# A change to a kernel

A Trainium2 kernel in Tile. Each change is traced through the code before it is run; then its result is given, and at the end why.

## The inputs

From the reference program:

~~~python
D_MODEL = 2048
BATCH = 1
SEQ = 256
DEPTH = 1
CTX_LEN = 256
GRID_W = 64
HEAD_DIM = D_MODEL // 16
N_HEADS_A = 8
N_KV_A = 2
GQA_GROUP = N_HEADS_A // N_KV_A
WINDOW = 128
BLOCK = 128
N_HEADS_B = 8
NB_ROWS = 8
NB_COLS = 16
D_FF = ((8 * D_MODEL // 3 + 255) // 256) * 256
CONV_W = 3
ROPE_BASE = 10000.0
EPS = 1e-6
NEG_INF = -1e30
W_QA = N_HEADS_A * HEAD_DIM
W_KA = N_KV_A * HEAD_DIM
W_B = N_HEADS_B * HEAD_DIM
SPLIT_WIDTHS = (W_QA, W_KA, W_KA, W_B, W_B, W_B, D_MODEL, D_MODEL)
SPLIT_POINTS = tuple(sum(SPLIT_WIDTHS[:i + 1]) for i in range(len(SPLIT_WIDTHS) - 1))
D_IN = sum(SPLIT_WIDTHS)
kernel_name = 'hybrid_dit_window_gqa_natten_convffn'
_drawn_inputs = setup_inputs
def setup_inputs(seed: int = 0) -> dict:
    key = jax.random.key(seed)
    ks = jax.random.split(key, 20)
    def nrm(k, shape, scale):
        return jax.random.normal(k, shape, jnp.float32) * scale
    def gain(k):
        return 1.0 + nrm(k, (DEPTH, D_MODEL), 0.05)
    return {
        'x': nrm(ks[0], (BATCH, SEQ, D_MODEL), 1.0),
        'c': nrm(ks[1], (BATCH, D_MODEL), 1.0),
        'ctx': nrm(ks[2], (BATCH, CTX_LEN, D_MODEL), 1.0),
        'c_ctx': nrm(ks[3], (D_MODEL,), 1.0),
        'w_mod': nrm(ks[4], (DEPTH, D_MODEL, 6 * D_MODEL), D_MODEL ** -0.5),
        'b_mod': nrm(ks[5], (DEPTH, 6 * D_MODEL), 0.01),
        'g_attn_pre': gain(ks[6]),
        'g_attn_post': gain(ks[7]),
        'g_ffn_pre': gain(ks[8]),
        'g_ffn_post': gain(ks[9]),
        'w_in': nrm(ks[10], (DEPTH, D_MODEL, D_IN), D_MODEL ** -0.5),
        'sink_a': nrm(ks[11], (DEPTH, N_HEADS_A), 1.0),
        'rpb_b': nrm(ks[12], (DEPTH, N_HEADS_B, 2 * NB_ROWS - 1, 2 * NB_COLS - 1), 0.5),
        'w_br_a': nrm(ks[13], (DEPTH, W_QA, D_MODEL), W_QA ** -0.5),
        'w_br_b': nrm(ks[14], (DEPTH, W_B, D_MODEL), W_B ** -0.5),
        'w_o': nrm(ks[15], (DEPTH, D_MODEL, D_MODEL), D_MODEL ** -0.5),
        'w_up': nrm(ks[16], (DEPTH, D_MODEL, 2 * D_FF), D_MODEL ** -0.5),
        'conv_w': nrm(ks[17], (DEPTH, CONV_W, 2 * D_FF), CONV_W ** -0.5),
        'conv_b': nrm(ks[18], (DEPTH, 2 * D_FF), 0.01),
        'w_down': nrm(ks[19], (DEPTH, D_FF, D_MODEL), D_FF ** -0.5),
    }
def setup_inputs(seed=0):
    import zlib
    import numpy as np
    out = dict(_drawn_inputs(seed))
    spreads = {}
    factors = {'b_mod': 2.933, 'sink_a': 8.0, 'conv_b': 8.0}
    for name, (base, spread) in spreads.items():
        noise = np.random.default_rng([zlib.crc32(name.encode()), seed]).standard_normal(out[name].shape)
        drawn = base * np.exp(spread * noise) if base else spread * noise
        out[name] = jnp.asarray(drawn.astype(out[name].dtype))
    for name, factor in factors.items():
        out[name] = (out[name] * factor).astype(out[name].dtype)
    return out
~~~

## The kernel

This version passes the check below. Parts that the changes do not touch are left out, as marked.

~~~python
from contextlib import ExitStack
import numpy as np
import concourse.bass as bass
import concourse.tile as tile
from concourse import mybir
from concourse._compat import with_exitstack
from concourse.masks import make_identity
F32 = mybir.dt.float32
F32R = mybir.dt.float32r
AF = mybir.ActivationFunctionType
ALU = mybir.AluOpType
P = 128
D = 2048
KT = D // P
S = 256
L = 256
T2 = S + L
HD = 128
NHA, NKVA, NHB = 8, 2, 8
GRP = NHA // NKVA
DFF = 5632
FT = DFF // P
NMOD = 96
EPS = 1e-6
NEG = -1e30
SCALE = HD ** -0.5
C_BMOD = 0
C_GPRE1 = 96
C_GPOST1 = 112
C_GPRE2 = 128
C_GPOST2 = 144
C_CW = 160
C_CB = C_CW + 3 * 2 * FT
C_SINK = C_CB + 2 * FT
NCOL = C_SINK + NHA
B_V = 0
B_Q = 10
B_BR = B_Q + 16
B_WO = B_BR + 48
B_UP = B_WO + 16
B_DN = B_UP + 88
NBLK = B_DN + 44
NK1 = 6
NK2 = NKVA + NHB - NK1
KW = (NKVA + NHB) * P
@with_exitstack
def layer_kernel(ctx, tc, xc, xt, ccol, crow, wm_sc, wm_sh, wm_b, cols, wk, ws, rope, mask_a, bias_b, out):
    nc = tc.nc
    sync = nc.sync
    cp = ctx.enter_context(tc.tile_pool(name="cp", bufs=1))
    wp = ctx.enter_context(tc.tile_pool(name="wp", bufs=2))
    up = ctx.enter_context(tc.tile_pool(name="up", bufs=2))
    ps = ctx.enter_context(tc.tile_pool(name="ps", bufs=1, space=bass.MemoryType.PSUM))
    def acc(name):
        return ps.tile([P, 512], F32, tag="a", bufs=6, name=name)
    def bank(name):
        return ps.tile([P, 512], F32, tag="b", bufs=2, name=name)
    col = cp.tile([P, NCOL], F32, name="col")
    cc = cp.tile([P, KT, 32], F32, name="cc")
    ident = cp.tile([P, P], F32, name="ident")
    ones = cp.tile([P, P], F32, name="ones")
    modx = cp.tile([P, 64], F32, name="modx")
    gcol = cp.tile([P, 2, KT], F32, name="gcol")
    bgc = cp.tile([P, KT], F32, name="bgc")
    eps = cp.tile([P, 1], F32, name="eps")
# ... lines 66 to 71 left out
    cr = cp.tile([KT, P], F32, name="cr")
# ... lines 73 to 77 left out
    nmod = [0]
    def raw_block(src, shape=(P, 2048)):
        nraw[0] += 1
        r = wp.tile([P, 2048], F32, tag="raw", bufs=4, name=f"raw{nraw[0]}")
        n = int(np.prod(shape[1:]))
        v = r[:, :n]
        sync.dma_start(out=v if len(shape) == 2 else v.rearrange("p (a b) -> p a b", a=shape[1]), in_=src)
        return v
    def split(hi, lo, src, after=None):
        with ExitStack() as es:
            if after:
                es.enter_context(tc.issue_after(after[0]))
            nc.scalar.activation(hi, src, AF.Copy)
        with ExitStack() as es:
            if after:
                es.enter_context(tc.issue_after(after[1]))
            nc.vector.tensor_tensor(out=lo, in0=src, in1=hi, op=ALU.subtract)
    def halves(r, pool=None, after=None):
        n = r.shape[-1]
        b = 1 if pool else 2
        h = (pool or wp).tile([P, 2048], F32R, tag="wh", bufs=b, name=f"wh{nraw[0]}")
        lo = (pool or wp).tile([P, 2048], F32R, tag="wl", bufs=b, name=f"wl{nraw[0]}")
        split(h[:, :n], lo[:, :n], r, after)
        return h, lo
# ... lines 102 to 104 left out
    raws, parts, nblk, place, queue = {}, {}, [0], {}, {}
    def load_to(i):
        for q in range(min(i, len(srcs) - 1) + 1):
            if q not in raws:
                raws[q] = raw_block(*srcs[q])
    def split_to(i):
        load_to(i)
        for q in range(min(i, len(srcs) - 1) + 1):
            if q not in parts:
                parts[q] = halves(raws[q], place.get(q), queue.get(q))
    def block(ahead=2):
        i = nblk[0]
        nblk[0] += 1
        split_to(i + 1)
        load_to(i + ahead)
        return parts[i]
    def mm2(pt, wh, wl, act, k0, n, kk0, first, last, step=P, off=0):
        for i in range(n):
            a = act[:, kk0 + i]
            w = slice((k0 + i) * step + off, (k0 + i) * step + off + P)
            nc.tensor.matmul(pt[:, :], wh[:, w], a, start=first and i == 0, stop=False, skip_group_check=True)
            nc.tensor.matmul(pt[:, :S], wl[:, w], a[:, 0], start=False, stop=last and i == n - 1, skip_group_check=True)
    def add_halves(out_, pt, nm):
        t = up.tile([P, S], F32, tag="half", bufs=2, name=f"half_{nm}")
        nc.scalar.activation(t[:], pt[:, S:], AF.Copy)
        nc.vector.tensor_tensor(out=out_, in0=pt[:, :S], in1=t[:], op=ALU.add)
    def rstd_of(pt, dst):
        nc.scalar.activation(dst, pt, AF.Sqrt, scale=1.0 / D, bias=eps[:, 0:1])
        nc.vector.reciprocal(dst, dst)
    held, mod_end = [], [48]
    def load_mod():
        if nmod[0] + len(held) < mod_end[0]:
            held.append(raw_block(wm_b[nmod[0] + len(held)]))
    def mods(n, row, ahead=1):
        for _ in range(min(n, mod_end[0] - nmod[0])):
            if not held:
                load_mod()
            r = held.pop(0)
            j = nmod[0]
            nmod[0] += 1
            if ahead:
                load_mod()
            nc.vector.scalar_tensor_tensor(
                out=r, in0=r, scalar=1.0, in1=row, op0=ALU.mult, op1=ALU.mult, accum_out=modx[:, j : j + 1])
    def silu_row(pool):
        r = pool.tile([P, D], F32, tag="crb", bufs=1, name=f"crb{nmod[0]}")
        sync.dma_start(out=r, in_=sild.rearrange("a b -> (a b)").partition_broadcast(P))
        return r
    def warm_sqrt(src, nm):
        t = up.tile([P, 1], F32, tag="warm", bufs=1, name=f"warm_{nm}")
        nc.scalar.activation(t[:], src, AF.Sqrt)
    def gain_row(i, j0, g0, dst):
        g = up.tile([P, KT], F32, tag="half", bufs=2, name=f"gr{i}")
        nc.vector.tensor_tensor(
            out=g[:], in0=modx[:, j0 : j0 + KT], in1=col[:, C_BMOD + 32 + j0 : C_BMOD + 32 + j0 + KT], op=ALU.add)
        nc.vector.tensor_tensor(out=g[:], in0=g[:], in1=col[:, g0 : g0 + KT], op=ALU.mult)
        pt = bank(f"ptg{i}")
        nc.tensor.transpose(pt[:KT, :P], g[:], ident[:])
        e = up.tile([P, P], F32, tag="half", bufs=2, name=f"ge{i}")
        nc.scalar.activation(e[:KT, :], pt[:KT, :P], AF.Copy)
        sync.dma_start(out=ggd[i], in_=e[:KT, :])
        sync.dma_start(out=dst, in_=ggd[i].rearrange("a b -> (a b)").partition_broadcast(P))
    zs = ExitStack()
    with ExitStack() as mx:
        hp = mx.enter_context(tc.tile_pool(name="hp", bufs=1))
        hx = hp.tile([P, KT, 2, S], F32R, name="hx")
        with ExitStack() as at:
            ap = at.enter_context(tc.tile_pool(name="ap", bufs=1, side="right"))
            kT = ap.tile([P, NKVA + NHB, T2], F32, name="kT")
            def rope_of(t, which, nm):
                tr = vp.tile([P, S], F32, tag="tr", name=f"tr_{nm}")
                for a, b in ((0, 64), (64, 0)):
                    nc.scalar.activation(tr[a : a + 64, :], t[b : b + 64, :], AF.Copy)
                nc.vector.tensor_tensor(out=t, in0=t, in1=rp[:, 2 * which], op=ALU.mult)
                nc.vector.tensor_tensor(out=tr[:], in0=tr[:], in1=rp[:, 2 * which + 1], op=ALU.mult)
                nc.vector.tensor_tensor(out=t, in0=t, in1=tr[:], op=ALU.add)
            kv = at.enter_context(ExitStack())
            hcp = kv.enter_context(tc.tile_pool(name="hcp", bufs=1))
            hc = hcp.tile([P, KT, 2, L], F32R, name="hc")
            shc = hcp.tile([P, KT, 32], F32, name="shc")
            hh = (hx, hc)
            st = kv.enter_context(ExitStack())
            sp = st.enter_context(tc.tile_pool(name="sp", bufs=1, side="right"))
            xn = sp.tile([P, KT, T2], F32, name="xn")
            ssq = sp.tile([P, T2], F32, name="ssq")
            rs = sp.tile([P, T2], F32, name="rs")
            Gc = sp.tile([P, KT, 2], F32, name="Gc")
# ... lines 192 to 196 left out
            rsc = {}
            def load_sc(k):
                if k < KT:
                    rsc[k] = raw_block(wm_sc[k])
            def scale_of(k):
                r = rsc[k]
                pm = bank(f"pm{k}")
                for q in range(KT):
                    j = q % 4
                    nc.tensor.matmul(
                        pm[32 * j : 32 * j + 32, :P], cc[:, q, :], r[:, q * P : q * P + P], start=q < 4, stop=q >= KT - 4)
                ev = sp.tile([P, P], F32, tag="ev", bufs=2, name=f"ev{k}")
                nc.scalar.activation(ev[:], pm[:, :P], AF.Copy)
                pt = bank(f"ptm{k}")
                nc.tensor.transpose(pt[:, :P], ev[:], ident[:])
                red = sp.tile([P, 2], F32, tag="red", bufs=2, name=f"red{k}")
                nc.vector.tensor_reduce(
                    out=red[:], in_=pt[:, :P].rearrange("p (j w) -> p w j", j=4)[:, 0:2, :],
                    axis=mybir.AxisListType.X, op=ALU.add)
                nc.vector.tensor_scalar(
                    out=Gc[:, k, :], in0=red[:], scalar1=col[:, C_GPRE1 + k : C_GPRE1 + k + 1],
                    scalar2=bgc[:, k : k + 1], op0=ALU.mult, op1=ALU.add)
                hf = sp.tile([P, T2], F32, tag="hf", bufs=2, name=f"hg{k}")
                for v in range(2):
                    nc.vector.tensor_scalar(
                        out=hf[:, v * S : v * S + S], in0=xn[:, k, v * S : v * S + S], scalar1=Gc[:, k, v : v + 1],
                        scalar2=None, op0=ALU.mult)
                for v in range(2):
                    split(hh[v][:, k, 0], hh[v][:, k, 1], hf[:, v * S : v * S + S])
                sq = sp.tile([P, T2], F32, tag="sq", bufs=2, name=f"sq{k}")
                nc.scalar.activation(sq[:], xn[:, k], AF.Square)
                nc.gpsimd.tensor_tensor(out=ssq[:], in0=ssq[:], in1=sq[:], op=ALU.add)
            def keys(pk, wh, wl, o, k):
                w = slice(o, o + P)
                for a, wt in ((0, wh), (1, wh), (0, wl)):
                    for v in range(2):
                        nc.tensor.matmul(
                            pk[:, v * S : v * S + S], wt[:, w], hh[v][:, k, a],
                            start=k == 0 and a == 0 and wt is wh and v == 0, stop=k == KT - 1 and wt is wl,
                            skip_group_check=True)
            load_sc(0)
            sync.dma_start(out=cr, in_=crow)
            nc.scalar.activation(cr[:], cr[:], AF.Silu)
            sync.dma_start(out=xn[:, 0:2], in_=xc[:, 0:2])
            load_to(0)
            load_sc(1)
            scale_of(0)
            pk = [acc(f"pk{i}") for i in range(NK1)]
            for k in range(KT):
                if k % 2 == 0 and k + 2 < KT:
                    sync.dma_start(out=xn[:, k + 2 : k + 4], in_=xc[:, k + 2 : k + 4])
                load_sc(k + 2)
                if k % 2 == 0:
                    wh, wl = block(1)
                if k + 1 < KT:
                    scale_of(k + 1)
                else:
                    pss = bank("pss")
                    nc.tensor.matmul(pss[:], ones[:], ssq[:], start=True, stop=True)
                    rstd_of(pss[:], rs[:])
                for i in range(NK1):
                    keys(pk[i], wh, wl, (k % 2) * NK1 * P + i * P, k)
            for i in range(NK1):
                nc.vector.tensor_tensor(out=kT[:, i], in0=pk[i][:], in1=rs[:], op=ALU.mult)
            sync.dma_start(out=sild, in_=cr)
            pm = bank("pmsh")
            pk = [acc(f"pk{NK1 + i}") for i in range(NK2)]
            rsh = {k: raw_block(wm_sh[k]) for k in range(2)}
            for g in range(4):
                wh, wl = block(1)
                for k in range(4 * g, 4 * g + 4):
                    if k + 2 < KT:
                        rsh[k + 2] = raw_block(wm_sh[k + 2])
                    for j in range(4):
                        nc.tensor.matmul(
                            pm[32 * j : 32 * j + 32, :], cc[:, k, :], rsh[k][:, 512 * j : 512 * j + 512],
                            start=k == 0, stop=k == KT - 1)
                    nc.vector.tensor_tensor(out=xn[:, k], in0=xn[:, k], in1=rs[:], op=ALU.mult)
                    for i in range(NK2):
                        keys(pk[i], wh, wl, (k % 4) * NK2 * P + i * P, k)
            ev = sp.tile([P, 512], F32, tag="hf", bufs=2, name="evsh")
            nc.scalar.activation(ev[:], pm[:], AF.Copy)
            pt = bank("ptsh")
            for b in range(4):
                nc.tensor.transpose(pt[:, b * P : b * P + P], ev[:, b * P : b * P + P], ident[:])
            view = pt[:].rearrange("p (b j w) -> p j b w", b=4, j=4, w=32)
            bm = col[:, C_BMOD : C_BMOD + KT].rearrange("p (j b) -> p j b", j=4)
            for v in range(2):
                nc.vector.tensor_tensor(
                    out=shc[:].rearrange("p (j b) w -> p j b w", j=4)[:, :, :, v],
                    in0=view[:, :, :, v], in1=bm, op=ALU.add)
            for k in range(KT):
                if k in (0, 3):
                    for i in (0, 1) if k == 0 else (2, 3):
                        nc.vector.tensor_tensor(out=kT[:, NK1 + i], in0=pk[i][:], in1=rs[:], op=ALU.mult)
                hf = sp.tile([P, T2], F32, tag="hf", bufs=2, name=f"hf{k}")
                for v in range(2):
                    h_ = hf[:, v * S : v * S + S]
                    nc.vector.tensor_scalar(
                        out=h_, in0=xn[:, k, v * S : v * S + S], scalar1=Gc[:, k, v : v + 1],
                        scalar2=shc[:, k, v : v + 1], op0=ALU.mult, op1=ALU.add)
                    split(hh[v][:, k, 0], hh[v][:, k, 1], h_)
            st.close()
            vp = at.enter_context(tc.tile_pool(name="vp", bufs=1, side="right"))
            vv = vp.tile([P, 4, 1280], F32, name="vv")
            cbp = kv.enter_context(tc.tile_pool(name="cbp", bufs=1))
            rp = vp.tile([P, 4, S], F32, name="rp")
            sync.dma_start(out=rp, in_=rope)
            bz = vp.tile([P, 7, S], F32, name="bz")
            crb = silu_row(cbp)
            sync.dma_start(out=bz[:, 0:2], in_=mask_a)
            nc.gpsimd.memset(bz[:, 6], 0.0)
            pc = bank("pc")
            nkc = [0]
            def key_shift(n):
                for _ in range(n):
                    k = nkc[0]
                    nkc[0] += 1
                    r = raw_block(wk[k], (P, KW))
                    for j in range(4):
                        n_ = min(384, KW - 384 * j)
                        nc.tensor.matmul(
                            pc[32 * j : 32 * j + 32, :n_], shc[:, k, :], r[:, 384 * j : 384 * j + n_],
                            start=k == 0, stop=k == KT - 1)
            nb = 0
            for c, (n0, nw, per) in enumerate(((0, 512, 4), (512, 512, 4), (1024, 256, 8))):
                pv = [acc(f"pv{c}_{i}") for i in range(4)]
                for g in range(KT // per):
# ... lines 325 to 339 left out
                    if nb == 9:
                        ev = cbp.tile([P, 384], F32, tag="evk", name="evk")
# ... lines 342 to 345 left out
                        for b in range(3):
                            nc.tensor.transpose(pt[:, b * P : b * P + P], ev[:, b * P : b * P + P], ident[:])
                        kb = cbp.tile([P, 384], F32, tag="kb", name="kb")
                        nc.vector.tensor_copy(kb[:], pt[:, :384])
                        for i in range(NKVA + NHB):
                            for v in range(2):
                                o_ = (i % 3) * P + 32 * (i // 3) + v
                                nc.scalar.activation(
                                    kT[:, i, v * S : v * S + S], kT[:, i, v * S : v * S + S], AF.Identity, bias=kb[:, o_ : o_ + 1])
                for i in range(4):
                    nc.scalar.activation(vv[:, i, n0 : n0 + nw], pv[i][:, :nw], AF.Copy)
            kv.close()
            gq = mx.enter_context(tc.tile_pool(name="gq", bufs=2))
            sgs = {}
            op = mx.enter_context(tc.tile_pool(name="op", bufs=1))
            ob = op.tile([P, 2 * NHA, S], F32, name="ob")
            at2 = at.enter_context(tc.tile_pool(name="at2", bufs=2, side="right"))
            def gate_done(j, i):
                def f(pg):
                    g = gq.tile([P, S], F32, tag=f"g{i}", name=f"g{j}_{i}")
                    add_halves(g[:], pg, f"g{j}_{i}")
                    sgs[j, i] = g
                return f
            qs, ra = {}, {}
            def q_split(hd, t):
                qs[hd] = at2.tile([P, 2, S], F32R, tag="q", bufs=3, name=f"q{hd}")
                split(qs[hd][:, 0], qs[hd][:, 1], t)
            def q_rope(hd):
                if hd < NHA:
                    t = ra.pop(hd)
                    rope_of(t[:], 0, f"q{hd}")
                    q_split(hd, t[:])
            def q_done(hd):
                def f(pq):
                    qt_ = at2.tile([P, S], F32, tag="rq", bufs=1, name=f"rq{hd}")
                    if hd < NHA:
                        ra[hd] = qt_
                        add_halves(qt_[:], pq, f"q{hd}")
                    else:
                        t = up.tile([P, S], F32, tag="half", name=f"qb{hd}")
                        nc.scalar.activation(t[:], pq[:, S:], AF.Copy, scale=SCALE)
                        nc.vector.scalar_tensor_tensor(
                            out=qt_[:], in0=pq[:, :S], scalar=SCALE, in1=t[:], op0=ALU.mult, op1=ALU.add)
                        q_split(hd, qt_[:])
# ... lines 390 to 392 left out
            def fill(half):
                if half == 0:
                    n = len(todo)
                    if not n:
                        return
                    cur[:] = [block(2), acc(f"pq{n}"), todo.pop(0)]
                if cur:
                    (wh, wl), pq, done = cur
                    mm2(pq, wh, wl, hx, 8 * half, 8, 8 * half, half == 0, half == 1)
                    if half == 1:
                        done(pq)
                        cur.clear()
            pTs, sms, ks, vs = {}, {}, {}, {}
            def keys_of(hd):
                i = NHB + hd // GRP if hd < NHA else hd - NHA
                if i not in ks:
                    ks[i] = [at2.tile([P, T2], F32R, tag=f"k{q}", bufs=1, name=f"k{q}_{i}") for q in range(2)]
                    split(ks[i][0][:], ks[i][1][:], kT[:, i])
                return ks[i]
            def vals_of(hd):
                i = hd // GRP if hd < NHA else 2 + hd - NHA
                if i not in vs:
                    vs[i] = [at2.tile([P, 4, P], F32R, tag=f"v{q}", bufs=1, name=f"v{q}_{i}") for q in range(2)]
                    split(vs[i][0][:], vs[i][1][:], vv[:, :, i * P : i * P + P])
                return vs[i]
            def scores(hd):
# ... lines 419 to 423 left out
                st_ = at2.tile([P, 2, 4], F32, tag="st", bufs=3, name=f"st{hd}")
                for qt in range(2):
# ... lines 426 to 429 left out
                    sm = sms[hd, qt] = at2.tile([P, T2], F32, tag="sm", bufs=4, name=f"sm{hd}_{qt}")
# ... lines 431 to 442 left out
            def transposes(hd):
                pT = pTs[hd] = at2.tile([P, 4, 2, S], F32R, tag="pT", bufs=1, name=f"pT{hd}")
                for qt in range(2):
                    pt = bank(f"pt{hd}_{qt}")
                    for b in range(4):
                        nc.tensor.transpose(pt[:, b * P : b * P + P], sms[hd, qt][:, b * P : b * P + P], ident[:])
                    cs = slice(qt * P, qt * P + P)
                    split(pT[:, :, 0, cs], pT[:, :, 1, cs], pt[:].rearrange("p (b q) -> p b q", b=4))
            def values(hd):
                vh, vl = vals_of(hd)
                po = acc(f"po{hd}")
                for b in range(4):
                    for q, (v_, a) in enumerate(((vh, 0), (vh, 1), (vl, 0))):
                        nc.tensor.matmul(
                            po[:, :S], v_[:, b], pTs[hd][:, b, a], start=b == 0 and q == 0, stop=b == 3 and q == 2)
                nc.scalar.activation(ob[:, hd], po[:, :S], AF.Copy)
            NH = NHA + NHB
# ... lines 460 to 482 left out
        zp = zs.enter_context(tc.tile_pool(name="zp", bufs=1, side="right"))
        zz = zp.tile([P, KT, 2, S], F32R, name="zz")
        br = zs.enter_context(ExitStack())
        gp = br.enter_context(tc.tile_pool(name="gp", bufs=2, side="right"))
        crb = silu_row(gp)
        oab = gp.tile([P, 2 * NHA, 2, S], F32R, bufs=1, name="oab")
        def gate(j, i):
            wh, wl = block()
            pg = acc(f"pg{j}_{i}")
            mm2(pg, wh, wl, hx, 0, KT, 0, True, True)
            mods(1 if nmod[0] < 40 else 0, crb[:], nmod[0] < 39)
            gate_done(j, i)(pg)
            nc.scalar.activation(sgs[j, i][:], sgs[j, i][:], AF.Sigmoid)
        for j in range(KT):
            if j == 0:
                for g in ((0, 0), (0, 1), (1, 0)):
                    nc.scalar.activation(sgs[g][:], sgs[g][:], AF.Sigmoid)
                gate(1, 1)
                for hd in range(2 * NHA):
                    split(oab[:, hd, 0], oab[:, hd, 1], ob[:, hd])
            elif j + 1 < KT:
                gate(j + 1, 0)
                gate(j + 1, 1)
            sg = [sgs[j, 0], sgs[j, 1]]
            wh, wl = block()
            for i in range(2):
                pb = acc(f"pb{j}_{i}")
                mm2(pb, wh, wl, oab, i * 8, 8, i * 8, True, True)
                t = gp.tile([P, S], F32, tag="bt", name=f"bt{j}_{i}")
                add_halves(t[:], pb, f"b{j}_{i}")
                nc.vector.tensor_tensor(out=sg[i][:], in0=sg[i][:], in1=t[:], op=ALU.mult)
            nc.vector.tensor_tensor(out=sg[0][:], in0=sg[0][:], in1=sg[1][:], op=ALU.add)
            split(zz[:, j, 0], zz[:, j, 1], sg[0][:])
        br.close()
    def norm_gain(act, nk, yg, grow, ss, nm, lead, done, extra=lambda c: None):
        for c in range(4):
            py = [acc(f"py_{nm}{c}_{t}") for t in range(2)]
            cs = slice(c * 512, c * 512 + 512)
            def part(wts, g, t):
                wh, wl = wts
                for kk in range(4):
                    k = 4 * g + kk
                    w = slice(kk * 512, kk * 512 + 512)
                    for q, (a, wt) in enumerate(((0, wh), (1, wh), (0, wl))):
                        nc.tensor.matmul(
                            py[t][:], act[:, k, a, t * P : t * P + P], wt[:, w],
                            start=k == 0 and q == 0, stop=k == nk - 1 and q == 2)
            def close(t):
                nc.scalar.activation(yg[:, t, cs], py[t][:], AF.Square, accum_out=ss[:, t, c : c + 1])
                nc.vector.tensor_tensor(out=yg[:, t, cs], in0=py[t][:], in1=grow[:, cs], op=ALU.mult)
            n = nk // 4
            for g in range(n if c < 3 else n - lead):
                wts = block(3)
                for t in range(2):
                    part(wts, g, t)
                extra(c)
            if c < 3:
                for t in range(2):
                    close(t)
                if c == 1:
                    warm_sqrt(ss[:, 0, 0:1], nm)
            else:
                wts = []
                for g in range(n - lead, n):
                    wts.append(block(3))
                    part(wts[-1], g, 0)
                for t in range(2):
                    if t:
                        for i, g in enumerate(range(n - lead, n)):
                            part(wts[i], g, 1)
                    close(t)
                    done(t)
    def rstd_tok(ss, r):
        nc.vector.tensor_reduce(out=r, in_=ss, axis=mybir.AxisListType.X, op=ALU.add)
        rstd_of(r, r)
    hs = ctx.enter_context(ExitStack())
    h2p = hs.enter_context(tc.tile_pool(name="h2p", bufs=1))
    h2 = h2p.tile([P, KT, 2, S], F32R, name="h2")
    with ExitStack() as ys:
        yp = ys.enter_context(tc.tile_pool(name="yp", bufs=1))
        x1 = yp.tile([P, 2, D], F32, name="x1")
        sync.dma_start(out=x1, in_=xt)
        yg = yp.tile([P, 2, D], F32, name="yg")
        grow = yp.tile([P, D], F32, name="grow")
        ss = yp.tile([P, 2, 2, 4], F32, name="ss")
        r = yp.tile([P, 2, 2], F32, name="r")
        crb = silu_row(yp)
        gain_row(0, 0, C_GPOST1, grow)
        place[12 + B_UP - 1] = yp
        def residual(t):
            rstd_tok(ss[:, 0, t], r[:, 0, t : t + 1])
            for c in range(4):
                cs = slice(c * 512, c * 512 + 512)
                nc.vector.scalar_tensor_tensor(
                    out=x1[:, t, cs], in0=yg[:, t, cs], scalar=r[:, 0, t : t + 1], in1=x1[:, t, cs],
                    op0=ALU.mult, op1=ALU.add)
                nc.scalar.activation(yg[:, t, cs], x1[:, t, cs], AF.Square, accum_out=ss[:, 1, t, c : c + 1])
            rstd_tok(ss[:, 1, t], r[:, 1, t : t + 1])
            for c in range(4):
                cs = slice(c * 512, c * 512 + 512)
                if c % 2:
                    a_ = nc.scalar.activation(yg[:, t, cs], x1[:, t, cs], AF.Copy, scale=r[:, 1, t : t + 1])
                else:
                    v_ = nc.vector.tensor_scalar(
                        out=yg[:, t, cs], in0=x1[:, t, cs], scalar1=r[:, 1, t : t + 1], scalar2=None, op0=ALU.mult)
            sync.dma_start(out=x1d[:, t], in_=x1[:, t])
            if t:
                queue[12 + B_UP + 1] = (a_.ins, v_.ins)
        def last_mods(c):
            if nmod[0] == 48:
                return
            mods(1, crb[:])
            if nmod[0] == 48:
                nc.vector.tensor_tensor(
                    out=modx[:, 16:48], in0=modx[:, 16:48], in1=col[:, C_BMOD + 48 : C_BMOD + 80], op=ALU.add)
                nc.vector.scalar_tensor_tensor(
                    out=gcol[:, 1, :], in0=modx[:, 32:48], scalar=1.0, in1=col[:, C_GPRE2 : C_GPRE2 + KT],
                    op0=ALU.add, op1=ALU.mult)
        norm_gain(zz, KT, yg, grow, ss[:, 0], "o", 3, residual, last_mods)
        zs.close()
        for b in range(8):
            pt = bank(f"ptx{b}")
            for f in range(2):
                for t in range(2):
                    o_ = (2 * b + f) * P
                    nc.tensor.transpose(pt[:, f * S + t * P : f * S + t * P + P], yg[:, t, o_ : o_ + P], ident[:])
            for f in range(2):
                j = 2 * b + f
                g_, s_ = gcol[:, 1, j : j + 1], modx[:, 16 + j : 17 + j]
                nc.scalar.activation(h2[:, j, 0], pt[:, f * S : f * S + S], AF.Identity, scale=g_, bias=s_)
                t_ = up.tile([P, S], F32, tag="half", bufs=2, name=f"h2t{j}")
                nc.vector.tensor_scalar(
                    out=t_[:], in0=pt[:, f * S : f * S + S], scalar1=g_, scalar2=s_, op0=ALU.mult, op1=ALU.add)
                nc.vector.tensor_tensor(out=h2[:, j, 1], in0=t_[:], in1=h2[:, j, 0], op=ALU.subtract)
    fp = ctx.enter_context(tc.tile_pool(name="fp", bufs=1, side="right"))
    cv = hs.enter_context(tc.tile_pool(name="cv", bufs=2))
    crb = silu_row(cv)
    mod_end[0] = 64
    ff = fp.tile([P, FT, 2, S], F32R, name="ff")
    def conv(pu, f, i):
        u = cv.tile([P, S], F32, tag="u", name=f"u{f}")
        add_halves(u[:], pu, f"u{f}")
        a = cv.tile([P, S], F32, tag=f"a{i}", name=f"a{f}")
        cw = [col[:, C_CW + 3 * f + q : C_CW + 3 * f + q + 1] for q in range(3)]
        nc.scalar.activation(a[:], u[:], AF.Identity, scale=cw[1], bias=col[:, C_CB + f : C_CB + f + 1])
        nc.vector.scalar_tensor_tensor(
            out=a[:, 1:], in0=u[:, : S - 1], scalar=cw[0], in1=a[:, 1:], op0=ALU.mult, op1=ALU.add)
        nc.vector.scalar_tensor_tensor(
            out=a[:, : S - 1], in0=u[:, 1:], scalar=cw[2], in1=a[:, : S - 1], op0=ALU.mult, op1=ALU.add)
        return a
    def gate(j, a, g):
        nc.scalar.activation(g[:], g[:], AF.Silu)
        nc.vector.tensor_tensor(out=a[:], in0=a[:], in1=g[:], op=ALU.mult)
        split(ff[:, j, 0], ff[:, j, 1], a[:])
    pu = [acc(f"pu0_{i}") for i in range(4)]
    for g in range(4):
        wh, wl = block(3)
        for kk in range(4):
            k = 4 * g + kk
            for i in range(4):
                mm2(pu[i], wh, wl, h2, kk, 1, k, k == 0, k == KT - 1, step=512, off=i * P)
    for j in range(2):
        a, g = (conv(pu[2 * j + i], j + i * FT, i) for i in range(2))
        gate(j, a, g)
    for j in range(2, FT):
        uu = []
        for i in range(2):
            wh, wl = block(3)
            pu = acc(f"pu{j}_{i}")
            mm2(pu, wh, wl, h2, 0, KT, 0, True, True)
            mods(i if j % 2 == 0 and j > 3 else 0, crb[:])
            uu.append(conv(pu, j + i * FT, i))
        gate(j, *uu)
    hs.close()
    yp = ctx.enter_context(tc.tile_pool(name="yp2", bufs=1))
    x1 = yp.tile([P, 2, D], F32, name="x1b")
    sync.dma_start(out=x1, in_=x1d)
    yg = yp.tile([P, 2, D], F32, name="yg2")
    grow = yp.tile([P, D], F32, name="grow2")
    ss = yp.tile([P, 2, 4], F32, name="ss_2")
    r = yp.tile([P, 2], F32, name="r_2")
    gain_row(1, 48, C_GPOST2, grow)
    def finish(t):
        rstd_tok(ss[:, t], r[:, t : t + 1])
        for c in range(4):
            cs = slice(c * 512, c * 512 + 512)
            nc.vector.scalar_tensor_tensor(
                out=x1[:, t, cs], in0=yg[:, t, cs], scalar=r[:, t : t + 1], in1=x1[:, t, cs],
                op0=ALU.mult, op1=ALU.add)
            (sync if c % 2 else nc.scalar).dma_start(out=out[:, t, cs], in_=x1[:, t, cs])
    norm_gain(ff, FT, yg, grow, ss, "d", 2, finish)
def _constants():
    half = HD // 2
# ... lines 676 to 696 left out
_INS = ["xc", "xt", "ccol", "crow", "wm_sc", "wm_sh", "wm_b", "cols", "wk", "ws", "rope", "mask_a", "bias_b"]
def _layout(x, c, ctx, c_ctx, w_mod, b_mod, g_attn_pre, g_attn_post, g_ffn_pre, g_ffn_post,
# ... lines 699 to 702 left out
    def feat(a):
        return a.T.reshape(KT, P, -1).transpose(1, 0, 2)
    def cols_of(v):
        return v.reshape(-1, P).T
    def units(w):
        k, n = w.shape
        return w.reshape(k // P, P, n // P, P).transpose(2, 1, 0, 3)
# ... lines 710 to 723 left out
    ws = np.empty((NBLK, P, 2048), w_in.dtype)
    qa, ka, va, qb, kb, vb, ga, gb = np.split(w_in, np.cumsum([1024, 256, 256, 1024, 1024, 1024, 2048])[:7], axis=1)
    qa, ka = (a.reshape(D, -1, HD)[:, :, perm].reshape(D, -1) for a in (qa, ka))
    flat = lambda a: a.reshape(-1, P, 2048)
    o["wk"] = np.concatenate([kb, ka], axis=1).reshape(KT, P, KW)
    def slabs(w, n):
        k = 2048 // n
        return w.reshape(-1, k, P, w.shape[1] // n, n).transpose(3, 0, 2, 1, 4).reshape(-1, P, 2048)
    v = np.concatenate([va, vb], axis=1)
    ws[B_V : B_V + 8] = slabs(v[:, :1024], 512)
    ws[B_V + 8 : B_Q] = slabs(v[:, 1024:], 256)
    ws[B_Q : B_Q + 8] = flat(units(qa))
    ws[B_Q + 8 : B_BR] = flat(units(qb))
    gates = np.stack([flat(units(ga)), flat(units(gb))], axis=1)
    branch = np.concatenate(
        [units(f(w_br_a)[0]).reshape(KT, P, 1024), units(f(w_br_b)[0]).reshape(KT, P, 1024)], axis=2)
    ws[B_BR : B_BR + 2] = gates[0]
    br = ws[B_BR + 2 : B_WO - 1].reshape(KT - 1, 3, P, 2048)
    br[:, :2] = gates[1:]
    br[:, 2] = branch[:-1]
    ws[B_WO - 1] = branch[-1]
    ws[B_WO:B_UP] = slabs(f(w_o)[0], 512)
    wu = f(w_up)[0]
    first = np.concatenate([wu[:, i * P + q * DFF : i * P + q * DFF + P] for i in range(2) for q in range(2)], axis=1)
    ws[B_UP : B_UP + 4] = slabs(first, 512)
    u = flat(units(wu))
    ws[B_UP + 4 : B_DN : 2] = u[2:FT]
    ws[B_UP + 5 : B_DN : 2] = u[FT + 2 :]
    ws[B_DN:] = slabs(f(w_down)[0], 512)
    o["ws"] = ws
    o["rope"], o["mask_a"] = rope, mask
    bias = np.where(ok[None], f(rpb_b)[0][:, dr, dc], np.float32(NEG)).astype(np.float32)
    o["bias_b"] = bias.reshape(NHB, 2, P, S).transpose(0, 2, 1, 3)
    return {k: np.ascontiguousarray(o[k]) for k in _INS}
def kernel(**inputs):
# ... lines 759 to 765 left out
    for name in _INS:
        a = laid[name]
        arrays[f"in_{name}_dram"] = a
        args.append(nc.dram_tensor(f"in_{name}_dram", a.shape, _mybir.dt.from_np(a.dtype), kind="ExternalInput").ap())
    args.append(nc.dram_tensor("out_0_dram", (P, 2, D), _mybir.dt.from_np(np.dtype("float32")), kind="ExternalOutput").ap())
# ... lines 771 to 776 left out
~~~

## The check

Each version is built for the chip and then run in the instruction-level simulator with its race detector on. The run must end, and the outputs must be finite and agree with the reference within bounds. A version can fail by a data race, a semaphore race, a deadlock, NaN or inf, wrong values, a read of memory that it has not written, or a refusal by the build. The simulator fills memory that was never written with NaN and refuses most reads of bytes that still belong to an earlier tile. Tile gives a tile its slot at its first write; tiles of one tag take their slots in the order in which the code first writes them, while other ready work may be reordered; a deadlock over slots is found when the kernel is built.

## Change 1, to the kernel above

~~~diff
--- before.py
+++ after.py
@@ -164,6 +164,10 @@
         nc.scalar.activation(e[:KT, :], pt[:KT, :P], AF.Copy)
         sync.dma_start(out=ggd[i], in_=e[:KT, :])
         sync.dma_start(out=dst, in_=ggd[i].rearrange("a b -> (a b)").partition_broadcast(P))
+    def keep_busy(n, nm):
+        pt = bank(f"busy_{nm}")
+        for _ in range(n):
+            nc.tensor.matmul(pt[:, :P], ones[:], ident[:], start=True, stop=True)
     zs = ExitStack()
     with ExitStack() as mx:
         hp = mx.enter_context(tc.tile_pool(name="hp", bufs=1))
@@ -216,13 +220,11 @@
                 nc.vector.tensor_scalar(
                     out=Gc[:, k, :], in0=red[:], scalar1=col[:, C_GPRE1 + k : C_GPRE1 + k + 1],
                     scalar2=bgc[:, k : k + 1], op0=ALU.mult, op1=ALU.add)
-                hf = sp.tile([P, T2], F32, tag="hf", bufs=2, name=f"hg{k}")
                 for v in range(2):
-                    nc.vector.tensor_scalar(
-                        out=hf[:, v * S : v * S + S], in0=xn[:, k, v * S : v * S + S], scalar1=Gc[:, k, v : v + 1],
-                        scalar2=None, op0=ALU.mult)
-                for v in range(2):
-                    split(hh[v][:, k, 0], hh[v][:, k, 1], hf[:, v * S : v * S + S])
+                    h_, x_, g_ = hh[v][:, k], xn[:, k, v * S : v * S + S], Gc[:, k, v : v + 1]
+                    nc.scalar.activation(h_[:, 0], x_, AF.Copy, scale=g_)
+                    nc.vector.scalar_tensor_tensor(
+                        out=h_[:, 1], in0=x_, scalar=g_, in1=h_[:, 0], op0=ALU.mult, op1=ALU.subtract)
                 sq = sp.tile([P, T2], F32, tag="sq", bufs=2, name=f"sq{k}")
                 nc.scalar.activation(sq[:], xn[:, k], AF.Square)
                 nc.gpsimd.tensor_tensor(out=ssq[:], in0=ssq[:], in1=sq[:], op=ALU.add)
@@ -235,12 +237,15 @@
                             start=k == 0 and a == 0 and wt is wh and v == 0, stop=k == KT - 1 and wt is wl,
                             skip_group_check=True)
             load_sc(0)
+            sync.dma_start(out=xn[:, 0:1], in_=xc[:, 0:1])
+            load_to(0)
+            load_sc(1)
             sync.dma_start(out=cr, in_=crow)
             nc.scalar.activation(cr[:], cr[:], AF.Silu)
-            sync.dma_start(out=xn[:, 0:2], in_=xc[:, 0:2])
-            load_to(0)
-            load_sc(1)
+            sync.dma_start(out=xn[:, 1:2], in_=xc[:, 1:2])
+            keep_busy(13, "0")
             scale_of(0)
+            keep_busy(8, "1")
             pk = [acc(f"pk{i}") for i in range(NK1)]
             for k in range(KT):
                 if k % 2 == 0 and k + 2 < KT:
@@ -271,7 +276,11 @@
                         nc.tensor.matmul(
                             pm[32 * j : 32 * j + 32, :], cc[:, k, :], rsh[k][:, 512 * j : 512 * j + 512],
                             start=k == 0, stop=k == KT - 1)
-                    nc.vector.tensor_tensor(out=xn[:, k], in0=xn[:, k], in1=rs[:], op=ALU.mult)
+                    for v in range(2):
+                        x_ = xn[:, k, v * S : v * S + S]
+                        nc.vector.scalar_tensor_tensor(
+                            out=x_, in0=x_, scalar=Gc[:, k, v : v + 1], in1=rs[:, v * S : v * S + S],
+                            op0=ALU.mult, op1=ALU.mult)
                     for i in range(NK2):
                         keys(pk[i], wh, wl, (k % 4) * NK2 * P + i * P, k)
             ev = sp.tile([P, 512], F32, tag="hf", bufs=2, name="evsh")
@@ -289,13 +298,11 @@
                 if k in (0, 3):
                     for i in (0, 1) if k == 0 else (2, 3):
                         nc.vector.tensor_tensor(out=kT[:, NK1 + i], in0=pk[i][:], in1=rs[:], op=ALU.mult)
-                hf = sp.tile([P, T2], F32, tag="hf", bufs=2, name=f"hf{k}")
                 for v in range(2):
-                    h_ = hf[:, v * S : v * S + S]
-                    nc.vector.tensor_scalar(
-                        out=h_, in0=xn[:, k, v * S : v * S + S], scalar1=Gc[:, k, v : v + 1],
-                        scalar2=shc[:, k, v : v + 1], op0=ALU.mult, op1=ALU.add)
-                    split(hh[v][:, k, 0], hh[v][:, k, 1], h_)
+                    h_, x_, s_ = hh[v][:, k], xn[:, k, v * S : v * S + S], shc[:, k, v : v + 1]
+                    nc.scalar.activation(h_[:, 0], x_, AF.Identity, bias=s_)
+                    nc.vector.scalar_tensor_tensor(
+                        out=h_[:, 1], in0=x_, scalar=s_, in1=h_[:, 0], op0=ALU.add, op1=ALU.subtract)
             st.close()
             vp = at.enter_context(tc.tile_pool(name="vp", bufs=1, side="right"))
             vv = vp.tile([P, 4, 1280], F32, name="vv")
@@ -356,13 +363,13 @@
                     nc.scalar.activation(vv[:, i, n0 : n0 + nw], pv[i][:, :nw], AF.Copy)
             kv.close()
             gq = mx.enter_context(tc.tile_pool(name="gq", bufs=2))
-            sgs = {}
+            sgs, gpool = {}, [gq]
             op = mx.enter_context(tc.tile_pool(name="op", bufs=1))
             ob = op.tile([P, 2 * NHA, S], F32, name="ob")
             at2 = at.enter_context(tc.tile_pool(name="at2", bufs=2, side="right"))
             def gate_done(j, i):
                 def f(pg):
-                    g = gq.tile([P, S], F32, tag=f"g{i}", name=f"g{j}_{i}")
+                    g = gpool[j > 1].tile([P, S], F32, tag=f"g{i}", name=f"g{j}_{i}")
                     add_halves(g[:], pg, f"g{j}_{i}")
                     sgs[j, i] = g
                 return f
@@ -484,13 +491,14 @@
         zz = zp.tile([P, KT, 2, S], F32R, name="zz")
         br = zs.enter_context(ExitStack())
         gp = br.enter_context(tc.tile_pool(name="gp", bufs=2, side="right"))
+        gpool.append(gp)
         crb = silu_row(gp)
         oab = gp.tile([P, 2 * NHA, 2, S], F32R, bufs=1, name="oab")
         def gate(j, i):
             wh, wl = block()
             pg = acc(f"pg{j}_{i}")
             mm2(pg, wh, wl, hx, 0, KT, 0, True, True)
-            mods(1 if nmod[0] < 40 else 0, crb[:], nmod[0] < 39)
+            mods(1, crb[:])
             gate_done(j, i)(pg)
             nc.scalar.activation(sgs[j, i][:], sgs[j, i][:], AF.Sigmoid)
         for j in range(KT):
@@ -498,13 +506,16 @@
                 for g in ((0, 0), (0, 1), (1, 0)):
                     nc.scalar.activation(sgs[g][:], sgs[g][:], AF.Sigmoid)
                 gate(1, 1)
+                gate(2, 0)
+                gate(2, 1)
                 for hd in range(2 * NHA):
                     split(oab[:, hd, 0], oab[:, hd, 1], ob[:, hd])
-            elif j + 1 < KT:
-                gate(j + 1, 0)
-                gate(j + 1, 1)
+            elif j + 2 < KT:
+                gate(j + 2, 0)
+                gate(j + 2, 1)
             sg = [sgs[j, 0], sgs[j, 1]]
             wh, wl = block()
+            mods(1 if j else 0, crb[:])
             for i in range(2):
                 pb = acc(f"pb{j}_{i}")
                 mm2(pb, wh, wl, oab, i * 8, 8, i * 8, True, True)
@@ -514,7 +525,7 @@
             nc.vector.tensor_tensor(out=sg[0][:], in0=sg[0][:], in1=sg[1][:], op=ALU.add)
             split(zz[:, j, 0], zz[:, j, 1], sg[0][:])
         br.close()
-    def norm_gain(act, nk, yg, grow, ss, nm, lead, done, extra=lambda c: None):
+    def norm_gain(act, nk, yg, grow, ss, nm, lead, done, extra=None):
         for c in range(4):
             py = [acc(f"py_{nm}{c}_{t}") for t in range(2)]
             cs = slice(c * 512, c * 512 + 512)
@@ -535,7 +546,8 @@
                 wts = block(3)
                 for t in range(2):
                     part(wts, g, t)
-                extra(c)
+                if extra:
+                    extra(c, g)
             if c < 3:
                 for t in range(2):
                     close(t)
@@ -561,47 +573,45 @@
     with ExitStack() as ys:
         yp = ys.enter_context(tc.tile_pool(name="yp", bufs=1))
         x1 = yp.tile([P, 2, D], F32, name="x1")
-        sync.dma_start(out=x1, in_=xt)
+        def load_x(c, g):
+            if g == 0 and c in (1, 2):
+                sync.dma_start(out=x1[:, c - 1], in_=xt[:, c - 1])
         yg = yp.tile([P, 2, D], F32, name="yg")
         grow = yp.tile([P, D], F32, name="grow")
         ss = yp.tile([P, 2, 2, 4], F32, name="ss")
         r = yp.tile([P, 2, 2], F32, name="r")
-        crb = silu_row(yp)
+        nc.vector.tensor_tensor(
+            out=modx[:, 16:48], in0=modx[:, 16:48], in1=col[:, C_BMOD + 48 : C_BMOD + 80], op=ALU.add)
+        nc.vector.scalar_tensor_tensor(
+            out=gcol[:, 1, :], in0=modx[:, 32:48], scalar=1.0, in1=col[:, C_GPRE2 : C_GPRE2 + KT],
+            op0=ALU.add, op1=ALU.mult)
         gain_row(0, 0, C_GPOST1, grow)
         place[12 + B_UP - 1] = yp
         def residual(t):
             rstd_tok(ss[:, 0, t], r[:, 0, t : t + 1])
             for c in range(4):
                 cs = slice(c * 512, c * 512 + 512)
-                nc.vector.scalar_tensor_tensor(
+                v_ = nc.vector.scalar_tensor_tensor(
                     out=x1[:, t, cs], in0=yg[:, t, cs], scalar=r[:, 0, t : t + 1], in1=x1[:, t, cs],
                     op0=ALU.mult, op1=ALU.add)
-                nc.scalar.activation(yg[:, t, cs], x1[:, t, cs], AF.Square, accum_out=ss[:, 1, t, c : c + 1])
+                a_ = nc.scalar.activation(yg[:, t, cs], x1[:, t, cs], AF.Square, accum_out=ss[:, 1, t, c : c + 1])
+            if t == 0:
+                queue[12 + B_UP] = (a_.ins, v_.ins)
             rstd_tok(ss[:, 1, t], r[:, 1, t : t + 1])
             for c in range(4):
                 cs = slice(c * 512, c * 512 + 512)
                 if c % 2:
-                    a_ = nc.scalar.activation(yg[:, t, cs], x1[:, t, cs], AF.Copy, scale=r[:, 1, t : t + 1])
+                    nc.scalar.activation(yg[:, t, cs], x1[:, t, cs], AF.Copy, scale=r[:, 1, t : t + 1])
                 else:
-                    v_ = nc.vector.tensor_scalar(
+                    nc.vector.tensor_scalar(
                         out=yg[:, t, cs], in0=x1[:, t, cs], scalar1=r[:, 1, t : t + 1], scalar2=None, op0=ALU.mult)
             sync.dma_start(out=x1d[:, t], in_=x1[:, t])
-            if t:
-                queue[12 + B_UP + 1] = (a_.ins, v_.ins)
-        def last_mods(c):
-            if nmod[0] == 48:
-                return
-            mods(1, crb[:])
-            if nmod[0] == 48:
-                nc.vector.tensor_tensor(
-                    out=modx[:, 16:48], in0=modx[:, 16:48], in1=col[:, C_BMOD + 48 : C_BMOD + 80], op=ALU.add)
-                nc.vector.scalar_tensor_tensor(
-                    out=gcol[:, 1, :], in0=modx[:, 32:48], scalar=1.0, in1=col[:, C_GPRE2 : C_GPRE2 + KT],
-                    op0=ALU.add, op1=ALU.mult)
-        norm_gain(zz, KT, yg, grow, ss[:, 0], "o", 3, residual, last_mods)
+        norm_gain(zz, KT, yg, grow, ss[:, 0], "o", 3, residual, load_x)
         zs.close()
+        pu = [acc(f"pu0_{i}") for i in range(4)]
+        keep_busy(20, "2")
         for b in range(8):
-            pt = bank(f"ptx{b}")
+            pt = (acc if b % 2 else bank)(f"ptx{b}")
             for f in range(2):
                 for t in range(2):
                     o_ = (2 * b + f) * P
@@ -609,11 +619,13 @@
             for f in range(2):
                 j = 2 * b + f
                 g_, s_ = gcol[:, 1, j : j + 1], modx[:, 16 + j : 17 + j]
-                nc.scalar.activation(h2[:, j, 0], pt[:, f * S : f * S + S], AF.Identity, scale=g_, bias=s_)
+                a_ = nc.scalar.activation(h2[:, j, 0], pt[:, f * S : f * S + S], AF.Identity, scale=g_, bias=s_)
                 t_ = up.tile([P, S], F32, tag="half", bufs=2, name=f"h2t{j}")
                 nc.vector.tensor_scalar(
                     out=t_[:], in0=pt[:, f * S : f * S + S], scalar1=g_, scalar2=s_, op0=ALU.mult, op1=ALU.add)
-                nc.vector.tensor_tensor(out=h2[:, j, 1], in0=t_[:], in1=h2[:, j, 0], op=ALU.subtract)
+                v_ = nc.vector.tensor_tensor(out=h2[:, j, 1], in0=t_[:], in1=h2[:, j, 0], op=ALU.subtract)
+                if j == 3:
+                    queue[12 + B_UP + 1] = (a_.ins, v_.ins)
     fp = ctx.enter_context(tc.tile_pool(name="fp", bufs=1, side="right"))
     cv = hs.enter_context(tc.tile_pool(name="cv", bufs=2))
     crb = silu_row(cv)
@@ -634,25 +646,31 @@
         nc.scalar.activation(g[:], g[:], AF.Silu)
         nc.vector.tensor_tensor(out=a[:], in0=a[:], in1=g[:], op=ALU.mult)
         split(ff[:, j, 0], ff[:, j, 1], a[:])
-    pu = [acc(f"pu0_{i}") for i in range(4)]
     for g in range(4):
         wh, wl = block(3)
         for kk in range(4):
             k = 4 * g + kk
             for i in range(4):
                 mm2(pu[i], wh, wl, h2, kk, 1, k, k == 0, k == KT - 1, step=512, off=i * P)
-    for j in range(2):
-        a, g = (conv(pu[2 * j + i], j + i * FT, i) for i in range(2))
-        gate(j, a, g)
+    done = [lambda: gate(0, *(conv(pu[i], i * FT, i) for i in range(2))),
+            lambda: gate(1, *(conv(pu[2 + i], 1 + i * FT, i) for i in range(2)))]
+    def pair(j):
+        uu = []
+        def first(p):
+            uu.append(conv(p, j, 0))
+        def second(p):
+            gate(j, uu[0], conv(p, j + FT, 1))
+        return first, second
     for j in range(2, FT):
-        uu = []
-        for i in range(2):
+        for i, f in enumerate(pair(j)):
             wh, wl = block(3)
-            pu = acc(f"pu{j}_{i}")
-            mm2(pu, wh, wl, h2, 0, KT, 0, True, True)
             mods(i if j % 2 == 0 and j > 3 else 0, crb[:])
-            uu.append(conv(pu, j + i * FT, i))
-        gate(j, *uu)
+            while done:
+                done.pop(0)()
+            p = acc(f"pu{j}_{i}")
+            mm2(p, wh, wl, h2, 0, KT, 0, True, True)
+            done.append(lambda f=f, p=p: f(p))
+    done.pop()()
     hs.close()
     yp = ctx.enter_context(tc.tile_pool(name="yp2", bufs=1))
     x1 = yp.tile([P, 2, D], F32, name="x1b")
@@ -737,11 +755,12 @@
     gates = np.stack([flat(units(ga)), flat(units(gb))], axis=1)
     branch = np.concatenate(
         [units(f(w_br_a)[0]).reshape(KT, P, 1024), units(f(w_br_b)[0]).reshape(KT, P, 1024)], axis=2)
-    ws[B_BR : B_BR + 2] = gates[0]
-    br = ws[B_BR + 2 : B_WO - 1].reshape(KT - 1, 3, P, 2048)
-    br[:, :2] = gates[1:]
-    br[:, 2] = branch[:-1]
-    ws[B_WO - 1] = branch[-1]
+    ws[B_BR : B_BR + 4] = gates[:2].reshape(4, P, 2048)
+    ws[B_BR + 4 : B_BR + 6] = gates[2]
+    br = ws[B_BR + 6 : B_WO - 3].reshape(KT - 3, 3, P, 2048)
+    br[:, 0] = branch[:-3]
+    br[:, 1:] = gates[3:]
+    ws[B_WO - 3 : B_WO] = branch[-3:]
     ws[B_WO:B_UP] = slabs(f(w_o)[0], 512)
     wu = f(w_up)[0]
     first = np.concatenate([wu[:, i * P + q * DFF : i * P + q * DFF + P] for i in range(2) for q in range(2)], axis=1)
~~~

### Trace

1. Hunks in order.
 - `keep_busy`: n matmuls of `ones` by `ident` into a tag "b" bank.
 - `scale_of`: drops `hf`; writes `hh` directly from `xn` and `Gc`.
 - The startup loads are reordered, and two `keep_busy` calls are added.
 - The second key pass folds `Gc` into `xn`; the `hf` step becomes an add of `shc`.
 - Gate tiles: `gpool[j > 1]` picks `gq` or `gp`, tags g0 and g1.
 - The gate loop runs two ahead, and `mods` moves.
 - `norm_gain` passes `extra(c, g)`; `x1` loads late; the modx and gcol adds move up.
 - `pu` is made early; odd `ptx` tiles use tag "a"; the `queue` keys move.
 - The up loop defers its epilogues through `done`.
 - `ws` branch rows are reordered.

2. `keep_busy`: is a bank left held? `pt` is written by its own group with `start=True` and never read, so its release depends only on those matmuls. `ones` and `ident` are cp tiles whose fill lies in left-out lines. Both are already used later as matmul operands. Tag "b" has two slots, and the next bank waits only for TensorE, so nothing cycles here.

3. `scale_of`: ScalarE writes hi = Copy(x·g), then VectorE writes lo = x·g − hi, with `g_` a [P,1] pointer scalar. That is the old arithmetic without the intermediate tile `hf`. Both write SBUF and read SBUF, which is legal. For k=0, `xn[:, 0:1]` is loaded before it. For k=1, `xn[:, 1:2]` is loaded before `scale_of(1)`. For k=2, the `xc[:, k+2:k+4]` load of trip 0 covers it. All reads are written first.

4. Second pass: `xn` becomes xn·Gc·rs, in place with identical patterns. The later step is Identity with bias shc, and lo = (x + s) − hi. The old value was (xn·rs)·Gc + shc, so the values agree. All 16 k pass through the g loop before the final loop. The `hf` tag is now written once, by `evsh`. Values close on the unchanged algebra.

5. `ws` order against consumption. Layout: gates 0 and 1 (4 rows), gates 2 (2 rows), then 13 triples of branch[m], gates[m+3], then branch 13, 14 and 15; 4+2+39+3 = 48, which matches `B_WO = B_BR + 48`. Code: j=0 takes (1,1), (2,0), (2,1), branch 0; j=1 takes gates 3, branch 1; j=13 takes gates 15, branch 13; then 14 and 15. Same sequence.

6. Slots of the gate tiles. `gq` serves j=0 and 1. Every j ≥ 2 comes from `gp`, opened as `tc.tile_pool(name="gp", bufs=2, side="right")`, and the tile call `gpool[j > 1].tile([P, S], F32, tag=f"g{i}", ...)` gives no bufs of its own, so each of g0 and g1 has two slots.
 - j=0: gate(2,0) and gate(2,1) take slot 0 of each tag.
 - j=1: gate(3,0) and gate(3,1) take slot 1. The branch of j=1 consumes `sgs[1, ...]`, which lives in `gq`.
 - j=2: `gate(j + 2, 0)` writes g4_0 while g2_0 and g3_0 hold both slots. g2_0's last accessors are the multiply by `t`, the add and the split of j=2, all written later in that same trip.

 So the write of g4_0 waits for the consumption of g2_0. Can reordering let that consumption run first?

7. Follow the consumption. `sg[0]` of j=2 is multiplied by bt2_0, which `add_halves(t[:], pb, "b2_0")` makes. That needs a tile of `tag="half", bufs=2` in `up`. First writes of this tag in code order are half_g4_0, half_g4_1, half_b2_0.
 - half_g4_0 is written by ScalarE from pg4_0 and freed only after VectorE's add into g4_0, which waits for g2_0's slot.
 - half_g4_1 is likewise freed only after the add into g4_1, which waits for g2_1's slot.
 - half_b2_0 needs one of these two slots.

 g2_0 is freed only after bt2_0, which needs half_b2_0. The cycle is g4_0 → g2_0's release → bt2_0 → half_b2_0 → half_g4_0's release → g4_0. Does another half slot exist? The two slots are shared by the whole tag, and first writes keep code order, so half_b2_0 cannot overtake. No schedule breaks it. The earlier one-ahead loop had only j and j+1 alive, which two slots held; the new one has j, j+1 and j+2, and from j=2 all three are in `gp`.

8. Space at that point, since `gp` grew by 4096 bytes. Per partition: hx 32768, gq 4096, ob 16384, zz 32768, gp 8192+32768+2048+4096 = 47104, wp 65536, cp about 6144 from printed tiles, up about 2080. The total is about 206880 against about 212992 usable, the SBUF size that the Trainium skill gives for trn2 after the descriptor scratch. It fits on the printed tiles; left-out cp tiles are unknown.

9. `mods` count: 29 gate calls plus 15 branch calls give 44, capped by `mod_end` 48. The start count is in left-out lines; the old gate limit of 40 fits a start of 11, so 48 is reached before the moved modx add. `load_mod` stops at 48.

10. The rest.
 - `load_x` fills halves 0 and 1 of `x1` at c=1 and c=2, before `residual`.
 - `pu0` tiles are first written after the odd `ptx` tiles, so the early tile() call takes no slot; at most 4 of 6 are then in use.
 - `queue[12 + B_UP]` is set after that block was already split by the previous `block` call, so it has no effect.
 - `done` holds one entry per trip after the first, and the final pop finishes j=43.

11. The certain fault is the cycle of steps 6 and 7, at j=2 of the branch loop. It exists on every schedule and is found while slots are allocated, before any value is computed. No earlier refusal was found in the printed lines. The forecast is a deadlock reported by the build.

Verdict before the run: it deadlocks (chance of passing: 4 in 100).

### Result

The version deadlocked.

~~~text
DeadlockException: Deadlock detected!
Tile g4_0_5071 (needed by I-5074, InstTensorTensor from kernel.py::130) is waiting for a slot of tag 'g0' of pool 'gp' (bufs=2); all of that tag's slots are held by g2_0_4742, g3_0_4921.
Tile half_b2_0_5150 (needed by I-5151, InstActivation from kernel.py::129) is waiting for a slot of tag 'half' of pool 'up' (bufs=2); all of that tag's slots are held by half_g4_0_5072, half_g4_1_5119.
Tile g4_1_5118 (needed by I-5121, InstTensorTensor from kernel.py::130) is waiting for a slot of tag 'g1' of pool 'gp' (bufs=2); all of that tag's slots are held by g2_1_4789, g3_1_4968.
Tile pb3_0_5282 (needed by I-5283, InstMatmult from kernel.py::125) is waiting for a slot of tag 'a' of pool 'ps' (bufs=6); all of that tag's slots are held by pb2_0_5132, pb2_1_5154, pg4_0_5035, pg4_1_5082, pg5_0_5185, pg5_1_5232.
Tile wh128_5329 (needed by I-5331, InstActivation from kernel.py::90) is waiting for a slot of tag 'wh' of pool 'wp' (bufs=2); all of that tag's slots are held by wh124_5226, wh126_5273.
Tile raw134_5429 (needed by I-5430, InstDMACopy from kernel.py::84) is waiting for a slot of tag 'raw' of pool 'wp' (bufs=4); all of that tag's slots are held by raw127_5277, raw129_5333, raw131_5380, raw133_5427.
If the tiles on a line above must be live at the same time, raise bufs= for their tag or give some of them another tag.
  line 790, in kernel: with _tile.TileContext(nc) as tc:
~~~

## Trying a fix

Steps 6 and 7 found this: the message's first two lines are their cycle, `g4_0_5071` against `g2_0_4742` and `g3_0_4921`, and `half_b2_0_5150` against `half_g4_0_5072` and `half_g4_1_5119`. The repair reuses `gq`, idle after j=1, by alternating pools every two j.

~~~diff
--- before.py
+++ after.py
@@ -370,5 +370,5 @@
             def gate_done(j, i):
                 def f(pg):
-                    g = gpool[j > 1].tile([P, S], F32, tag=f"g{i}", name=f"g{j}_{i}")
+                    g = gpool[j // 2 % 2].tile([P, S], F32, tag=f"g{i}", name=f"g{j}_{i}")
                     add_halves(g[:], pg, f"g{j}_{i}")
                     sgs[j, i] = g
~~~

Two pools now give each tag four slots. The write for j+2 reuses the slot of j-2, whose last accessors precede it in code order, so `half` is freed and the cycle goes. Pool `gq` stays open through the loop, and no bytes are added to the version's space. Left to fear: space with the left-out tiles, or a later fault in the reordered loads, norms or deferred epilogues. Chance of passing: 83 in 100.

The patched version passed the check.

The pass confirms that four slots per tag break the cycle and that no later fault stops this check; the patched version was not run on a chip. The patch cures the fault for the check and keeps the two-trip lead, giving up none of the change. Running the gates of j+2 after trip j has consumed `sgs[j, i]`, with the `ws` rows reordered to match, would also serve, but would give up that lead.

## Why change 1 failed

The rule is slot lifetime: a producer may wait for a slot only if the readers that free it can run while it waits. A reader written after the producer is safe only when it needs neither the producer's result nor a slot that a waiting producer holds or, by the code order of first writes in a tag, must take first. At two slots per tag in one pool, the reader came after the producer in code order, behind the two `half` slots that the two waiting producers held. Before the change the gates ran one trip ahead, so two slots held j and j+1.

On a chip. The build stops while the instructions are being ordered, so no program exists and nothing reaches a chip.

The trace in hindsight. The forecast of a deadlock was right, and steps 6 and 7 decided it. One side remark is false: step 10's "at most 4 of 6" is too low, since nothing makes the four `pu0` tiles, first written at k=0, wait until `ptx7` is read out of its own tag "a" slot; six slots cover that, so it does no harm. Recounted: 29 + 15 = 44 `mods` calls, 4+2+39+3 = 48 rows, 206880 bytes at the branch loop. Step 2 leaned on left-out lines for the fill of `ones` and `ident`, step 8 for other `cp` tiles, and step 9 guessed a start of 11. The patched version keeps all of that and adds no bytes, so the doubts over space, `ws` order, the folded `Gc` and the late `x1` load are settled for this check.

To carry over. When a software pipeline is made one trip deeper, count the tiles of each tag that are live at the new first write against `bufs`. Then follow what frees the oldest one, including any temporary slots that the waiting producers already hold.
